# Moving the residual modulation of the MoE layer (XR affine and its row spreads) from before the expert loop to the kernel tail, with the tail's PSUM banks reassigned

A Trainium2 kernel in raw Bass, reviewed for correctness before it was run.

## The reference

~~~python
import jax, jax.numpy as jnp
from jax import lax
import numpy as np
D_MODEL = 1024
BATCH = 1
SEQ = 512
DEPTH = 2
GRID_W = 64
CTX_LEN = 256
N_MIXERS = 2
HEAD_DIM = 64
N_Q_HEADS = D_MODEL // HEAD_DIM
N_KV_HEADS = N_Q_HEADS // 4
GQA_GROUP = N_Q_HEADS // N_KV_HEADS
Q_DIM = N_Q_HEADS * HEAD_DIM
KV_DIM = N_KV_HEADS * HEAD_DIM
WINDOW = 128
ATTN_BLOCK = 128
ROPE_THETA = 10000.0
ROPE_AXIS_DIM = HEAD_DIM // 2
CONV_WIDTH = 3
D_FF_DENSE = 2816
N_EXPERTS = 8
TOP_K = 2
D_FF_EXPERT = 3584
MOE_BLOCK = 128
LN_EPS = 1e-5
MASK_VALUE = -1e30
DEEPNORM_ALPHA = (2 * DEPTH) ** 0.25
DEEPNORM_BETA = (8 * DEPTH) ** -0.25
N_ATTN_LAYERS = (DEPTH + N_MIXERS - 1) // N_MIXERS
N_CONV_LAYERS = DEPTH // N_MIXERS
N_DENSE_LAYERS = (DEPTH + 1) // 2
N_MOE_LAYERS = DEPTH // 2
kernel_name = 'hybrid_window_gqa_shortconv_moe_dit'
def layer_norm(x, g, b):
    xf = x.astype(jnp.float32)
    mu = xf.mean(-1, keepdims=True)
    var = jnp.square(xf - mu).mean(-1, keepdims=True)
    return ((xf - mu) * lax.rsqrt(var + LN_EPS) * g.astype(jnp.float32) + b.astype(jnp.float32)).astype(x.dtype)
def axial_rope_tables(rows_count, dtype):
    rows = jnp.repeat(jnp.arange(rows_count, dtype=jnp.float32), GRID_W)
    cols = jnp.tile(jnp.arange(GRID_W, dtype=jnp.float32), rows_count)
    inv_freq = ROPE_THETA ** (-jnp.arange(0, ROPE_AXIS_DIM, 2, dtype=jnp.float32) / ROPE_AXIS_DIM)
    ar = rows[:, None] * inv_freq
    ac = cols[:, None] * inv_freq
    ang = jnp.concatenate([ar, ar, ac, ac], axis=-1)
    return jnp.cos(ang).astype(dtype), jnp.sin(ang).astype(dtype)
def apply_rope(x, cos, sin):
    xr = x.reshape(x.shape[:-1] + (2, 2, ROPE_AXIS_DIM // 2))
    rot = jnp.stack([-xr[..., 1, :], xr[..., 0, :]], axis=-2).reshape(x.shape)
    return x * cos[:, None, :] + rot * sin[:, None, :]
def sink_softmax(logits, sink):
    m = jnp.maximum(logits.max(-1, keepdims=True), sink)
    p = jnp.exp(logits - m)
    return p / (p.sum(-1, keepdims=True) + jnp.exp(sink - m))
def windowed_latent_attention(q, k, v, k_ctx, v_ctx, sink):
    B, S = q.shape[:2]
    n_ctx = k_ctx.shape[1]
    n_blocks = S // ATTN_BLOCK
    span = ATTN_BLOCK + 2 * WINDOW
    pad = ((0, 0), (WINDOW, WINDOW), (0, 0), (0, 0))
    k_pad = jnp.pad(k, pad)
    v_pad = jnp.pad(v, pad)
    scale = HEAD_DIM ** -0.5
    def block(i):
        s0 = i * ATTN_BLOCK
        qb = lax.dynamic_slice_in_dim(q, s0, ATTN_BLOCK, axis=1)
        kb = lax.dynamic_slice_in_dim(k_pad, s0, span, axis=1)
        vb = lax.dynamic_slice_in_dim(v_pad, s0, span, axis=1)
        q_pos = s0 + jnp.arange(ATTN_BLOCK)
        k_pos = s0 - WINDOW + jnp.arange(span)
        valid = (jnp.abs(q_pos[:, None] - k_pos[None, :]) <= WINDOW) & (k_pos >= 0) & (k_pos < S)
        s_win = jnp.einsum('bqkgd,bnkd->bkgqn', qb, kb).astype(jnp.float32) * scale
        s_win = jnp.where(valid, s_win, MASK_VALUE)
        s_ctx = jnp.einsum('bqkgd,bckd->bkgqc', qb, k_ctx).astype(jnp.float32) * scale
        probs = sink_softmax(jnp.concatenate([s_ctx, s_win], axis=-1), sink)
        o = (jnp.einsum('bkgqc,bckd->bqkgd', probs[..., :n_ctx], v_ctx.astype(jnp.float32))
             + jnp.einsum('bkgqn,bnkd->bqkgd', probs[..., n_ctx:], vb.astype(jnp.float32)))
        return o.astype(q.dtype)
    out = lax.map(block, jnp.arange(n_blocks))
    return jnp.moveaxis(out, 0, 1).reshape(B, S, Q_DIM)
def context_attention(q, k, v, sink):
    B, C = q.shape[:2]
    s = jnp.einsum('bqkgd,bckd->bkgqc', q, k).astype(jnp.float32) * HEAD_DIM ** -0.5
    o = jnp.einsum('bkgqc,bckd->bqkgd', sink_softmax(s, sink), v.astype(jnp.float32))
    return o.astype(q.dtype).reshape(B, C, Q_DIM)
def attention_mixer(h, hc, w_qkv, w_o, sinks, cos, sin, update_ctx):
    B, S, _ = h.shape
    C = hc.shape[1]
    q, k, v = jnp.split(h @ w_qkv, [Q_DIM, Q_DIM + KV_DIM], axis=-1)
    q = apply_rope(q.reshape(B, S, N_Q_HEADS, HEAD_DIM), cos, sin).reshape(B, S, N_KV_HEADS, GQA_GROUP, HEAD_DIM)
    k = apply_rope(k.reshape(B, S, N_KV_HEADS, HEAD_DIM), cos, sin)
    v = v.reshape(B, S, N_KV_HEADS, HEAD_DIM)
    if update_ctx:
        q_c, k_c, v_c = jnp.split(hc @ w_qkv, [Q_DIM, Q_DIM + KV_DIM], axis=-1)
    else:
        k_c, v_c = jnp.split(hc @ w_qkv[:, Q_DIM:], [KV_DIM], axis=-1)
    k_c = k_c.reshape(B, C, N_KV_HEADS, HEAD_DIM)
    v_c = v_c.reshape(B, C, N_KV_HEADS, HEAD_DIM)
    sink = sinks.astype(jnp.float32).reshape(N_KV_HEADS, GQA_GROUP, 1, 1)
    out = windowed_latent_attention(q, k, v, k_c, v_c, sink) @ w_o
    out_c = None
    if update_ctx:
        q_c = q_c.reshape(B, C, N_KV_HEADS, GQA_GROUP, HEAD_DIM)
        out_c = context_attention(q_c, k_c, v_c, sink) @ w_o
    return out, out_c
def short_conv_mixer(h, w_in, conv_w, w_out):
    S = h.shape[1]
    b_gate, c_gate, val = jnp.split(h @ w_in, 3, axis=-1)
    u = c_gate * val
    half = CONV_WIDTH // 2
    u_pad = jnp.pad(u, ((0, 0), (half, half), (0, 0)))
    y = sum(conv_w[j] * u_pad[:, j:j + S] for j in range(CONV_WIDTH))
    return (b_gate * y) @ w_out
def swiglu(h, w1, w3, w2):
    return (jax.nn.silu(h @ w1) * (h @ w3)) @ w2
def moe_swiglu(h, w_router, w1, w3, w2):
    T, D = h.shape
    logits = (h @ w_router).astype(jnp.float32)
    top_logit, top_e = lax.top_k(logits, TOP_K)
    gates = jax.nn.softmax(top_logit, axis=-1)
    e_flat = top_e.reshape(-1).astype(jnp.int32)
    tok_flat = jnp.repeat(jnp.arange(T, dtype=jnp.int32), TOP_K)
    g_flat = gates.reshape(-1)
    order = jnp.argsort(e_flat)
    e_s, tok_s, g_s = e_flat[order], tok_flat[order], g_flat[order]
    counts = jnp.zeros((N_EXPERTS,), jnp.int32).at[e_flat].add(1)
    starts = jnp.cumsum(counts) - counts
    padded = (counts + MOE_BLOCK - 1) // MOE_BLOCK * MOE_BLOCK
    pends = jnp.cumsum(padded)
    pstarts = pends - padded
    dest = pstarts[e_s] + jnp.arange(T * TOP_K, dtype=jnp.int32) - starts[e_s]
    n_blocks = -(-(T * TOP_K) // MOE_BLOCK) + N_EXPERTS
    n_rows = n_blocks * MOE_BLOCK
    row_tok = jnp.full((n_rows,), T, jnp.int32).at[dest].set(tok_s)
    row_gate = jnp.zeros((n_rows,), jnp.float32).at[dest].set(g_s)
    block_e = jnp.minimum(jnp.searchsorted(pends, jnp.arange(n_blocks, dtype=jnp.int32) * MOE_BLOCK, side='right'), N_EXPERTS - 1)
    h_pad = jnp.concatenate([h, jnp.zeros((1, D), h.dtype)], axis=0)
    xb = h_pad[row_tok].reshape(n_blocks, MOE_BLOCK, D)
    def expert_block(args):
        xblk, e = args
        return swiglu(xblk, w1[e], w3[e], w2[e])
    yb = lax.map(expert_block, (xb, block_e)).reshape(n_rows, D)
    y = jax.ops.segment_sum(yb * row_gate[:, None], row_tok, num_segments=T + 1)
    return y[:T].astype(h.dtype)
def setup_inputs(seed: int = 0) -> dict:
    key = jax.random.key(seed)
    ks = jax.random.split(key, 22)
    D = D_MODEL
    def nrm(k, shape, scale):
        return jax.random.normal(k, shape, jnp.float32) * scale
    return {
        'x': nrm(ks[0], (BATCH, SEQ, D), 1.0),
        'c': nrm(ks[1], (BATCH, D), 1.0),
        'ctx': nrm(ks[2], (BATCH, CTX_LEN, D), 1.0),
        'c_ctx': nrm(ks[3], (D,), 1.0),
        'w_mod': nrm(ks[4], (DEPTH, D, 6 * D), 0.5 * D ** -0.5),
        'b_mod': nrm(ks[5], (DEPTH, 6 * D), 0.01),
        'ln_g': 1.0 + nrm(ks[6], (DEPTH, 2, D), 0.02),
        'ln_b': nrm(ks[7], (DEPTH, 2, D), 0.02),
        'attn_w_qkv': nrm(ks[8], (N_ATTN_LAYERS, D, Q_DIM + 2 * KV_DIM), D ** -0.5),
        'attn_w_o': nrm(ks[9], (N_ATTN_LAYERS, Q_DIM, D), Q_DIM ** -0.5 * DEEPNORM_BETA),
        'attn_sink': nrm(ks[10], (N_ATTN_LAYERS, N_Q_HEADS), 0.5),
        'conv_w_in': nrm(ks[11], (N_CONV_LAYERS, D, 3 * D), D ** -0.5),
        'conv_w': nrm(ks[12], (N_CONV_LAYERS, CONV_WIDTH, D), CONV_WIDTH ** -0.5),
        'conv_w_out': nrm(ks[13], (N_CONV_LAYERS, D, D), D ** -0.5 * DEEPNORM_BETA),
        'ffn_w1': nrm(ks[14], (N_DENSE_LAYERS, D, D_FF_DENSE), D ** -0.5),
        'ffn_w3': nrm(ks[15], (N_DENSE_LAYERS, D, D_FF_DENSE), D ** -0.5),
        'ffn_w2': nrm(ks[16], (N_DENSE_LAYERS, D_FF_DENSE, D), D_FF_DENSE ** -0.5 * DEEPNORM_BETA),
        'moe_router': nrm(ks[17], (N_MOE_LAYERS, D, N_EXPERTS), D ** -0.5),
        'moe_w1': nrm(ks[18], (N_MOE_LAYERS, N_EXPERTS, D, D_FF_EXPERT), D ** -0.5),
        'moe_w3': nrm(ks[19], (N_MOE_LAYERS, N_EXPERTS, D, D_FF_EXPERT), D ** -0.5),
        'moe_w2': nrm(ks[20], (N_MOE_LAYERS, N_EXPERTS, D_FF_EXPERT, D), D_FF_EXPERT ** -0.5 * DEEPNORM_BETA),
    }
def reference(x, c, ctx, c_ctx, w_mod, b_mod, ln_g, ln_b, attn_w_qkv, attn_w_o, attn_sink,
              conv_w_in, conv_w, conv_w_out, ffn_w1, ffn_w3, ffn_w2,
              moe_router, moe_w1, moe_w3, moe_w2):
    B, S, D = x.shape
    ROWS = S // GRID_W
    cos, sin = axial_rope_tables(ROWS, x.dtype)
    silu_c = jax.nn.silu(c)
    silu_cc = jax.nn.silu(c_ctx)
    xc = ctx
    for i in range(DEPTH):
        mi = i // N_MIXERS
        fi = i // 2
        is_attn = i % N_MIXERS == 0
        is_dense = i % 2 == 0
        update_ctx = any(j % N_MIXERS == 0 for j in range(i + 1, DEPTH))
        sh1, sc1, g1, sh2, sc2, g2 = jnp.split((silu_c @ w_mod[i] + b_mod[i])[:, None, :], 6, axis=-1)
        h = x * (1 + sc1) + sh1
        if is_attn or update_ctx:
            csh1, csc1, cg1, csh2, csc2, cg2 = jnp.split(silu_cc @ w_mod[i] + b_mod[i], 6)
            hc = xc * (1 + csc1) + csh1
        if is_attn:
            mix, mix_c = attention_mixer(h, hc, attn_w_qkv[mi], attn_w_o[mi], attn_sink[mi], cos, sin, update_ctx)
        else:
            mix = short_conv_mixer(h, conv_w_in[mi], conv_w[mi], conv_w_out[mi])
            mix_c = short_conv_mixer(hc, conv_w_in[mi], conv_w[mi], conv_w_out[mi]) if update_ctx else None
        x = layer_norm(DEEPNORM_ALPHA * x + g1 * mix, ln_g[i, 0], ln_b[i, 0])
        if update_ctx:
            xc = layer_norm(DEEPNORM_ALPHA * xc + cg1 * mix_c, ln_g[i, 0], ln_b[i, 0])
        h = x * (1 + sc2) + sh2
        if update_ctx:
            hc = xc * (1 + csc2) + csh2
        if is_dense:
            ff = swiglu(h, ffn_w1[fi], ffn_w3[fi], ffn_w2[fi])
            ff_c = swiglu(hc, ffn_w1[fi], ffn_w3[fi], ffn_w2[fi]) if update_ctx else None
        else:
            tokens = h.reshape(-1, D)
            n_c = 0
            if update_ctx:
                n_c = hc.shape[0] * hc.shape[1]
                tokens = jnp.concatenate([hc.reshape(-1, D), tokens], axis=0)
            y_all = moe_swiglu(tokens, moe_router[fi], moe_w1[fi], moe_w3[fi], moe_w2[fi])
            ff = y_all[n_c:].reshape(h.shape)
            ff_c = y_all[:n_c].reshape(hc.shape) if update_ctx else None
        x = layer_norm(DEEPNORM_ALPHA * x + g2 * ff, ln_g[i, 1], ln_b[i, 1])
        if update_ctx:
            xc = layer_norm(DEEPNORM_ALPHA * xc + cg2 * ff_c, ln_g[i, 1], ln_b[i, 1])
    return x
_drawn_inputs = setup_inputs
def setup_inputs(seed=0):
    import zlib
    import numpy as np
    out = dict(_drawn_inputs(seed))
    spreads = {}
    factors = {'ctx': 6.689, 'c_ctx': 3.238, 'b_mod': 6.411, 'attn_sink': 64.0}
    for name, (base, spread) in spreads.items():
        noise = np.random.default_rng([zlib.crc32(name.encode()), seed]).standard_normal(out[name].shape)
        drawn = base * np.exp(spread * noise) if base else spread * noise
        out[name] = __import__('jax').numpy.asarray(drawn.astype(out[name].dtype))
    for name, factor in factors.items():
        out[name] = (out[name] * factor).astype(out[name].dtype)
    return out
~~~

## The kernel before

This version passed the check below.

Parts that the change does not touch are left out, as marked.

~~~python
from contextlib import ExitStack, contextmanager
import concourse.bass as bass
from concourse import mybir
F32 = mybir.dt.float32
F32R = mybir.dt.float32r
I32 = mybir.dt.int32
U32 = mybir.dt.uint32
ALU = mybir.AluOpType
ACT = mybir.ActivationFunctionType
AX = mybir.AxisListType
P = 128
D = 1024
KD = D // P
T = 512
CTX = 256
HD = 64
NH = 16
NKV = 4
FF = 2816
NE = 8
FE = 3584
UNIT = 2048
BLK = 128
NBLK = T // BLK
WIN = 3 * BLK
NKEY = CTX + WIN
FF_PARTS = (8, 6, 8)
GROUPS = FE // 512
CAP = 256
MAX_OVER = 2 * T // (CAP + 1)
N_ROWS = (NE + MAX_OVER) * CAP
PIECE = 32
PIECE_MAX = 64
PIECE_ROWS = N_ROWS
PIECE_AREA = PIECE + PIECE_MAX
PIECE_STORES = 6
ALL_ZEROED = 16 * (N_ROWS + MAX_OVER * CAP) // P
ALPHA = 4 ** 0.25
EPS = 1e-5
SCALE = HD ** -0.5
MASKED = -1e30
DOWN6 = ([0, 1], [2, 3, 4], [5, 6, 7])
NPAIR = NBLK * NH // 2
CTX0, CTX1, LEFT, MID, RIGHT = range(5)
SEGMENTS = [
# ... lines 46 to 48 left out
N_PRE = sum(n * b for _, n, b in SEGMENTS)
PLAN = [
# ... lines 51 to 54 left out
NORMS = {"o": 1, "dn2": 2, "co": 3}
MOD_A = 8
MOD_E = 12
MOD_B = 4
N_MODB = 7
MOD_AT = {"dn0": 0, "up1": 1, "dn1": 2, "up2": 3, "up2b": 4, "co": 5}
SM = {}
# ... lines 62 to 66 left out
N_SM = _o
RC = {"ones": (0, 128), "upper": (128, 256), "iota": (256, 264), "base": (264, 272)}
N_RC = 272
# ... lines 70 to 96 left out
def program(nc, small, xT_in, ctxT_in, rope, maskin, rconst, lnrow, w_mod, w_pre, w_moe, out):
    with ExitStack() as ctx:
        def sem(name):
            return ctx.enter_context(nc.semaphore(name))
# ... lines 101 to 115 left out
        RAWU = [put(f"raw_pair{q}", [P, 2, KD, 256], F32) for q in range(2)]
        RAW = [RAWU[i // 2][:, i % 2].rearrange("p k n -> p (k n)") for i in range(4)]
        o_hi = cur[0]
        HI = [put(f"hi{i}", [P, UNIT], F32R) for i in range(3)]
        o_lo = cur[0]
        LO = [put(f"lo{i}", [P, UNIT], F32R) for i in range(3)]
        o_xz = cur[0]
        XZ = put("xz", [P, KD, T], F32)
        o_ah = cur[0]
        AH = put("ah", [P, KD, T], F32R)
        o_al = cur[0]
        AL = put("al", [P, KD, T], F32R)
        o_small = cur[0]
        SMALL = put("small", [P, N_SM], F32)
        HF = put("hf", [P, 2, PIECE_MAX], F32, o_small + 4 * SM["bmod"][0])
        assert 2 * PIECE_MAX <= SM["bmod"][1] - SM["bmod"][0]
        MOD = put("mod", [P, 2, 2 * 48], F32)
        COEF = put("coef", [P, 4, 4, KD], F32)
        CG = put("cg", [P, KD], F32)
        SILC = put("silc", [P, KD, 2], F32)
        IDR = put("idr", [P, P], F32R)
        NRM = put("nrm", [P, NH], F32)
        NM = put("nm", [P, NH], F32)
        LSUM = put("lsum", [P, NH], F32)
        ES = put("es", [P, NH], F32)
        RS = put("rs", [P, NH], F32)
        NSINK = put("nsink", [P, NH], F32)
        CWG = put("cwg", [P, 3, 2], F32)
        cur[0] = (cur[0] + 63) // 64 * 64
        r2 = cur[0]
        Q = put("q", [P, KD, T], F32, r2)
        CX = put("cx", [P, KD, CTX], F32, r2)
        K = put("k", [P, 2, T], F32, r2 + 16384)
        V = put("v", [P, NBLK, 256], F32, r2 + 20480)
        KC = put("kc", [P, 2, CTX], F32, r2 + 24576)
        VC = put("vc", [P, 2, 256], F32, r2 + 26624)
        MASK = put("mask", [P, 2 * BLK], F32R, r2 + 28672)
        PR = [put(f"pr{i}", [P, NKEY], F32, r2 + 29696 + 2560 * i) for i in range(4)]
        NT = [put(f"nt{i}", [P, 2, BLK], F32, r2 + 39936 + 1024 * i) for i in range(2)]
        PTS = [put(f"pts{i}", [P, 10, BLK], F32, r2 + 41984 + 5120 * i) for i in range(2)]
        RROW = [put(f"rrow{i}", [P, 2, BLK], F32, r2 + 52224 + 1024 * i) for i in range(2)]
        SA = put("sa", [P, NH], F32, r2 + 54272)
        o = r2 + 47104
        CXH = put("cxh", [P, KD, CTX], F32R, o)
        CXL = put("cxl", [P, KD, CTX], F32R, o + 8192)
        COS = put("cos", [P, T], F32, o + 16384)
        SIN = put("sin", [P, T], F32, o + 18432)
        ROT = put("rot", [P, T], F32, o + 20480)
        MASKF = put("maskf", [P, 2 * BLK], F32, o + 22528)
        FH = put("fh", [P, KD, T], F32R, r2)
        FL = put("fl", [P, KD, T], F32R, r2 + 16384)
        SG = [put(f"sg{i}", [P, T], F32, r2 + 32768 + 2048 * i) for i in range(2)]
        CS = put("cs", [P, 2, T], F32, r2 + 32768)
        UP = put("up", [P, 2, T + 2], F32, r2 + 36864)
        YC = put("yc", [P, 2, T], F32, r2 + 40992)
        o = limit // 32 * 32 - 18432
        ZS = put("zs", [P, T], F32, r2 + 62784)
        QS = put("qs", [P, T], F32, r2 + 64832)
        MOM = put("mom", [P, 2, NBLK], F32, o + 4096)
        MSQ = put("msq", [P, NBLK], F32, o + 4160)
        VAR = put("var", [P, NBLK], F32, o + 4192)
        RSTD = put("rstd", [P, NBLK], F32, o + 4224)
        SHIFTS = put("shifts", [P, NBLK], F32, o + 4256)
        SQ = [put(f"sq{i}", [P, T], F32, o + 10240 + 2048 * i) for i in range(2)]
        TMP = [put(f"tmp{i}", [P, T], F32, o + 14336 + 2048 * i) for i in range(2)]
        TM2 = put("tm2", [P, 2, T], F32, o + 14336)
        assert r2 + 47104 + 28672 <= limit and r2 + 45152 <= o
        HT = put("ht", [P, 4, D], F32, o_al)
        XTH = put("xth", [P, KD, CAP], F32R, o_xz)
        XTL = put("xtl", [P, KD, CAP], F32R, o_xz + 8192)
        XR = put("xr", [P, 4, D], F32, r2)
        RAW += [put(f"raw{i}", [P, UNIT], F32, r2 + 16384 + 8192 * (i - 4)) for i in (4, 5)]
        XG = put("xg", [P, 2, D], F32, r2 + 32768)
        HH = put("hh", [P, 2, CAP], F32R, r2 + 40960)
        HL = put("hl", [P, 2, CAP], F32R, r2 + 43008)
        SE = put("se", [P, 2, CAP], F32, r2 + 45056)
        HE = put("he", [P, 2, CAP], F32, r2 + 47104)
        HIA = put("hia", [P, 2, KD, 256], F32R, o_hi)
        LOA = put("loa", [P, 2, KD, 256], F32R, o_lo)
        HIB = put("hib", [P, 2, KD, 256], F32R, o_ah)
        LOB = put("lob", [P, 2, KD, 256], F32R, o_al)
        HI5 = put("hi5", [P, UNIT], F32R, r2 + 49152)
        LO5 = put("lo5", [P, UNIT], F32R, r2 + 57344)
        RT = put("rt", [P, N_RC], F32, r2 + 45088)
        ZT = put("zt", [P, 512], F32, o_hi + 22528)
        WRA = put("wra", [P, KD, NE + 1], F32, r2 + 62784)
        WRB = put("wrb", [P, KD, NE], F32, r2 + 63072)
        WSUM = put("wsum", [P, 2 * NE], F32, r2 + 63328)
        CSB = put("csb", [P, 2 * NE], F32, r2 + 63392)
        ZL = put("zl", [P, 4 * (NE + 1) + 4], F32, r2 + 63456)
        MP = [put(f"mp{i}", [P, 512], F32, o_lo + 16384 + 2048 * i) for i in range(4)]
        MP += [put(f"mp{i}", [P, 512], F32, o_hi + 18432 + 2048 * (i - 4)) for i in (4, 5)]
        SILP = put("silp", [P, KD, 32], F32, o_hi + 16384)
        SEL = put("sel", [P, 2], F32, o_hi + 17408)
        RAWM = put("rawm", [P, UNIT], F32, r2 + 46176)
        MSB = put("msb", [P, 2 * MOD_B, 256], F32, r2 + 54368)
        o = r2 + 65536
        LG = put("lg", [P, 4, NE], F32, o + 1088)
        MX = put("mx", [P, 4, 8], F32, o + 1216)
        IX = put("ix", [P, 4, 8], U32, o + 1344)
        IXF = put("ixf", [P, 4, 2], F32, o + 1472)
        OH = put("oh", [P, 2, 4, NE], F32, o + 1504)
        MM = put("mm", [P, 4, NE], F32, o + 1760)
        DD = put("dd", [P, 4, 4], F32, o + 1888)
        PB = put("pb", [P, 4, NE], F32, o + 1952)
        PT1 = put("pt1", [P, 4, NE], F32, o + 2080)
        DF = put("df", [P, 2, 4], F32, o + 2208)
        RF = put("rf", [P, 16], F32, o + 2240)
        OV = put("ov", [P, 3, NE], F32, o + 2304)
        ADJ = put("adj", [P, NE], F32, o + 2400)
        XTF = put("xtf", [P, KD, PIECE_MAX], F32, r2 + 65536)
        OP = put("op", [P, 2, 4, NE], F32, r2 + 65536)
        TTF = put("ttf", [P, NE, GROUPS], F32, r2 + 65792)
        BACK = put("back", [P, 2, 4], U32, o + 2592)
        PIECE_ADD = put("piece_add", [P, NE], F32, o + 2624)
        PIECED = put("pieced", [P, NE], F32, o + 2656)
        INP = put("inp", [P, 4, NE], F32, o + 2688)
        TT = put("tt", [P, NE * GROUPS], I32, o + 2816)
        BEFORE = put("before", [P, NE], F32, o + 3040)
        assert o + 3072 <= r2 + 68608
        YS = put("ys", [P, 2, D], F32, r2 + 68608)
        o = r2 + 68000 // 32 * 32
        DI = put("di", [P, 2, 4], U32, o)
        GA = put("ga", [P, 2, 4], F32, o + 32)
        RI = put("ri", [P, 16], I32, o + 64)
        assert o + 128 <= limit
        LNR = put("lnr", [P, 2, D], F32, base)
        G2R = put("g2r", [P, D], F32, base + 8192)
        DG = put("dg", [P, KD, P], F32, base + 12288)
        YG = [[put(f"yg{i}{c}", [P, D], F32, base + 16384 + 8192 * i + 4096 * c) for c in range(2)] for i in range(4)]
        ZF = [put(f"zf{i}", [P, D], F32, base + 49152 + 4096 * i) for i in range(4)]
        JUNK = [put(f"junk{i}", [P, D], F32, base + 65536 + 8704 * i) for i in range(2)]
        DGA = put("dga", [P, 8, P], F32, base + 69632)
        ST = put("st", [P, 2, 4], F32, base + 73728)
        STV = put("stv", [P, 4], F32, base + 73760)
        STR = put("str", [P, 4], F32, base + 73792)
        SQM = put("sqm", [P, 4], F32, base + 73856)
        PS = ctx.enter_context(nc.psum_tensor("ps", [P, 8, 512], F32))
        xg_d = nc.dram_tensor("dispatched_x", [N_ROWS, D], F32).ap()
        yg_d = nc.dram_tensor("expert_y", [N_ROWS + NE * PIECE_AREA, D], F32).ap()
# ... lines 256 to 283 left out
        mask_ready, pos_full, gate_in, gate_exp = map(sem, ("choice_ready", "pos_full", "gate_in", "gate_exp"))
        wra_ready, wsum_ready, spread_full, ht_ready, xr_ready = map(sem, (
            "router_scaled", "router_sums", "affine_rows_full", "ht_ready", "xr_ready"))
        tr_full, tr_free = sem("rows_full"), sem("rows_free")
        dest_ready, routed, back_ready = sem("dest_ready"), sem("routed"), sem("gather_rows_ready")
# ... lines 289 to 295 left out
        y_done, pool_turn = sem("expert_y_done"), sem("pool_turn")
        dg_ready, g2_full, g2_ready = sem("dg_ready"), sem("g2_full"), sem("g2_ready")
        yg_in = [sem(f"yg_in{i}") for i in range(4)]
        dga_ready, y_mixed, zf_ready, st_ready, n_ready = map(sem, (
            "gate_diag_ready", "y_mixed", "zf_ready", "st_ready", "n_ready"))
        v_ready, sdf_ready, out_ready, out_done = map(sem, ("v_ready", "sdf_ready", "out_ready", "out_done"))
# ... lines 302 to 304 left out
        ident = sm("ident")
        mean_w = sm("mean")
        bmod = sm("bmod").rearrange("p (v t) -> p v t", v=2)
        lng = sm("lng").rearrange("p (s k) -> p s k", s=4)
# ... lines 309 to 313 left out
        PSF = PS[:, :, :].rearrange("p b n -> p (b n)")
        def raw8(s):
            return RAW[s][:].rearrange("p (k n) -> p k n", k=KD)
        HALF = T // 2
# ... lines 318 to 328 left out
        WHERE = {0: (0, 0), 1: (1, 1), 2: (2, 3), 3: (3, 4), 4: (5, 2), 5: (4, 5)}
        READER = {0: 0, 1: 0, 2: 1, 3: 1, 4: 2, 5: 3}
        HI_OF = {0: HIA[:, 0], 1: HIA[:, 1], 2: HIB[:, 0], 3: HIB[:, 1], 4: HI[2][:].rearrange("p (k n) -> p k n", k=KD),
                 5: HI5[:].rearrange("p (k n) -> p k n", k=KD)}
        LO_OF = {0: LOA[:, 0], 1: LOA[:, 1], 2: LOB[:, 0], 3: LOB[:, 1], 4: LO[2][:].rearrange("p (k n) -> p k n", k=KD),
                 5: LO5[:].rearrange("p (k n) -> p k n", k=KD)}
        RAW_TURN = {("raw", r): 1 for r in range(6)}
        XT_ORDER = (0, 1, 3, 2)
# ... lines 337 to 368 left out
        ROWS_AT = 2816
# ... lines 370 to 375 left out
        def attention_act(act, first_done):
            act.preload_act_table(ACT.Exp)
            for s in range(1, NPAIR + 4):
                p = s - 2
                if 0 <= p < NPAIR:
                    act.wait_ge(pt_full, turns_before(p) + 1)
                    if p >= 2:
                        act.wait_ge(av_done, p - 1)
                    act.activation(PTS[p % 2][:, 0:4, :], turned(0, 4), ACT.Copy).then_inc(pta_ready, 1)
                q = s - 1
                if q < NPAIR:
# ... lines 387 to 397 left out
                if q % 2 and q >= 3 and (q - 3) // 2 < NPAIR // 2:
                    t = (q - 3) // 2
                    if q >= NPAIR:
                        act.wait_ge(rb_full, 1)
                    act.activation(RROW[t % 2][:], rows_view(), ACT.Copy).then_inc(rrow_ready, 1)
                if s % 2 and s >= 5:
                    t = (s - 5) // 2
                    act.wait_ge(nt_ready, t + 1)
                    act.activation(AH[batch_at(t)], NT[t % 2][:], ACT.Copy).then_inc(oh_ready, 1)
        def attention_dve(dve, tn, late):
            def link(ins):
# ... lines 409 to 630 left out
        def _(pool):
# ... lines 632 to 670 left out
            for i in range(4):
                pool.wait_ge(ht_ready, i + 1)
                for c in range(2):
                    pool.indirect_dma_start(xg_d[:, :], bass.IndirectOffsetOnAxis(ap=DI[:, c, i:i + 1], axis=0),
# ... lines 675 to 716 left out
        def _(act):
            t = Turns()
            def full_split(r, h):
                act.wait_ge(raw_loaded[r], t.n(("raw", r)) * 16)
                act.wait_ge(unit_done[h], t.n(("hs", h)))
                act.activation(HI[h][:], RAW[r][:], ACT.Copy).then_inc(hi_ready[h], 1)
            def done(h):
                act.wait_ge(unit_done[h], t.n(("ud", h)) + 1)
# ... lines 725 to 738 left out
            act.activation(SILP[:, :, 0:2], sm("cc").rearrange("p (k v) -> p k v", v=2), ACT.Silu).then_inc(silc_ready, 1)
            act.activation(IDR[:], ident, ACT.Copy).then_inc(idr_ready, 1)
            def mod_row(p):
                act.wait_ge(raw_used[2 * (p % 2) + 1], 2 + p // 2)
                act.activation(MP[p][:], PS[:, p, :], ACT.Copy).then_inc(mrow_ready, 1)
            for p in range(MOD_A // 2):
                mod_row(p)
# ... lines 746 to 748 left out
            def mod_part(e):
                act.wait_ge(raw_used[3], 4 + e)
                act.wait_ge(mod_full, 1)
                act.activation(MP[e][:], PS[:, 6, :], ACT.Copy).then_inc(mrow_ready, 1)
            def scale_x(stage, h, k):
                at = half_cols(h)
# ... lines 755 to 766 left out
            for k in range(KD):
                act.activation(XZ[:, k, :], XZ[:, k, :], ACT.Copy, scale=ALPHA).then_inc(alpha_done, 1)
            for r in (2, 3):
                t.skip(("raw", r), MOD_E // 2)
            act.wait_ge(mask_in, 16)
            act.activation(MASK[:], MASKF[:], ACT.Copy).then_inc(idr_ready, 1)
            def deviation(n):
                act.wait_ge(var_ready, n)
# ... lines 775 to 778 left out
            def modulated(stage, h, k):
# ... lines 780 to 785 left out
                act.wait_ge(t_ready, n + k + 1)
                act.activation(AH[:, k, at], TMP[k % 2][:, at], ACT.Copy).then_inc(ah_ready, 1)
            def normalised(stage):
                n = 2 * (stage - 1)
# ... lines 790 to 807 left out
            def high(j):
                r, h = WHERE[j]
                act.wait_ge(raw_loaded[r], t.n(("raw", r)) * 16)
                act.activation(HI_OF[j], raw8(r), ACT.Copy).then_inc(hi_ready[h], 1)
            def gated_tile(b, n, at):
                act.activation(SG[b][:], PS[:, 2 * b, :], ACT.Silu).then_inc(sg_ready, 1)
                act.wait_ge(f_ready, n)
                act.activation(FH[:, at, :].rearrange("p o n -> p (o n)"), TMP[b][:], ACT.Copy).then_inc(fh_ready, 1)
            fl = {"n": 0, "part": 0}
            for name, count, svs in PLAN:
# ... lines 818 to 843 left out
                if name == "conv":
                    def gate_tiles():
                        act.activation(CS[:], PS[:, 0:2, :], ACT.Copy).then_inc(cs_ready, 1)
                    def conv_tiles(i, at):
                        act.wait_ge(yc_ready, i + 1)
                        act.activation(FH[:, at, :], TM2[:], ACT.Copy).then_inc(fh_ready, 1)
                    done(0)
                    gate_tiles()
# ... lines 852 to 880 left out
                for j, h in enumerate(svs):
# ... lines 882 to 897 left out
                    if name == "kv" and j == 0:
                        act.activation(KC[:].rearrange("p a n -> p (a n)"), PS[:, 2, :], ACT.Copy).then_inc(kv_ready, 1)
                        mod_part(0)
                    if name == "kv" and j == 1:
                        act.activation(VC[:].rearrange("p a n -> p (a n)"), PS[:, 3, :], ACT.Copy).then_inc(kv_ready, 1)
                        act.wait_ge(kv_ready, 2)
                        act.sem_inc(pair_free[1], 1)
                        act.activation(V[:].rearrange("p (b a) n -> p b (a n)", b=2), PS[:, 4:6, :],
                                       ACT.Copy).then_inc(kv_ready, 1)
                        act.wait_ge(kv_ready, 3)
                        act.sem_inc(pair_free[2], 1)
# ... lines 909 to 917 left out
            for i in range(4):
                act.wait_ge(tr_full, i + 1)
                act.activation(XR[:, i, :].rearrange("p (b n) -> p b n", b=2), PS[:, 2 + 2 * (i % 2):4 + 2 * (i % 2), :],
                               ACT.Identity, bias=SHIFTS[:, i:i + 1], scale=RSTD[:, i:i + 1]).then_inc(tr_free, 1)
            act.wait_ge(gate_in, 1)
# ... lines 923 to 929 left out
            def hidden(q):
                act.wait_ge(ht_full, t.n("ht"))
                act.activation(HH[:].rearrange("p a n -> p (a n)"), PS[:, 2 * q, :], ACT.Copy)
                act.activation(HF[:], PS[:, 2 * q, :].rearrange("p (k n) -> p k n", k=2)[:, :, P:P + PIECE_MAX],
                               ACT.Copy).then_inc(hh_ready, 1)
            def token_tiles(i):
                q = XT_ORDER[i]
                act.wait_ge(xt_full, t.n("xt"))
                act.activation(XTH[:, 2 * q:2 * q + 2, :].rearrange("p k n -> p (k n)"), PS[:, q, :], ACT.Copy)
                act.activation(XTF[:, 2 * q:2 * q + 2, :],
                               PS[:, q, :].rearrange("p (k n) -> p k n", k=2)[:, :, P:P + PIECE_MAX],
                               ACT.Copy).then_inc(xth_ready, 1)
            def result(r):
                act.wait_ge(y_full, r)
                act.wait_ge(ys_free, r)
                act.activation(YS[:, 0, :].rearrange("p (b n) -> p b n", b=2), PS[:, 4:6, :], ACT.Copy).then_inc(ys_a, 1)
            def group(upto=None):
                silu(0)
# ... lines 948 to 985 left out
            n_over = act.value_load(RI[0:1, 11:12], min_val=0, max_val=MAX_OVER)
            with act.If(n_over > 0):
                with t.loop(act, n_over, turn_e) as x:
                    for j in range(5):
                        high(j)
                    for i in range(4):
                        token_tiles(i)
                    with t.loop(act, GROUPS - 1, turn):
                        group()
                    last_group(x + (NE + 1))
            act.preload_act_table(ACT.Sqrt)
            act.wait_ge(dg_ready, 1)
            for i in range(4):
                for c in range(2):
                    ins = act.activation(DGA[:, 2 * i + c, :], ident, ACT.Copy, scale=GA[:, c, i:i + 1])
            ins.then_inc(dga_ready, 1)
            act.wait_ge(g2_full, 1)
            act.activation(G2R[:].rearrange("p (b n) -> p b n", b=2), PS[:, 0:2, :], ACT.Copy).then_inc(g2_ready, 1)
            for i in range(4):
                act.wait_ge(zf_ready, i + 1)
                act.activation(JUNK[0][:], ZF[i][:], ACT.Copy, scale=1.0 / D, accum_out=ST[:, 0, i:i + 1]).then_inc(st_ready, 1)
                act.activation(JUNK[1][:], ZF[i][:], ACT.Square, scale=D ** -0.5, accum_out=ST[:, 1, i:i + 1]).then_inc(st_ready, 1)
                act.wait_ge(v_ready, i + 1)
                act.activation(STR[:, i:i + 1], STV[:, i:i + 1], ACT.Sqrt).then_inc(sdf_ready, 1)
        @block.vector
        def _(dve):
            t = Turns()
            def step(ins):
                ins.then_inc(dve_step, 1)
                dve.wait_ge(dve_step, t.n("step"))
            def split(r, h):
                dve.wait_ge(hi_ready[h], t.n(("hs", h)))
                dve.tensor_tensor(LO[h][:], RAW[r][:], HI[h][:].bitcast(F32), ALU.subtract).then_inc(raw_used[r], 1)
            def done(h):
                dve.wait_ge(unit_done[h], t.n(("ud", h)) + 1)
# ... lines 1021 to 1091 left out
            def router_weights():
                def spread(i):
                    return COEF[:, 3, i, :].rearrange("p (k o) -> p k o", o=1).to_broadcast([P, KD, NE])
                dve.memset(WRA[:, :, NE:NE + 1], 1.0 / D)
                dve.tensor_tensor(WRA[:, :, 0:NE], wr, spread(0), ALU.mult).then_inc(wra_ready, 1)
                step(dve.tensor_tensor(WRB[:], wr, spread(1), ALU.mult))
                dve.wait_ge(wra_ready, 1)
                dve.tensor_reduce(WSUM[:, 0:NE], WRA[:, :, 0:NE].rearrange("p k e -> p e k"), AX.X, ALU.add)
# ... lines 1100 to 1407 left out
            dve.tensor_tensor(DD[:, 0, :], MX[:, :, 1], MX[:, :, 0], ALU.subtract).then_inc(gate_in, 1)
            def affine_tile(dst, i, first, second):
                src = XR[:, i, :].rearrange("p (b n) -> p b n", b=2)
                d = dst[:, i, :].rearrange("p (b n) -> p b n", b=2)
                step(dve.tensor_tensor(d, src, PS[:, first:first + 2, :], ALU.mult))
                return dve.tensor_tensor(d, d, PS[:, second:second + 2, :], ALU.add)
            def row_tile(i):
                dve.wait_ge(tr_free, i + 1)
                affine_tile(HT, i, 0, 6).then_inc(ht_ready, 1)
            dve.wait_ge(spread_full, 2)
            row_tile(0)
            dve.wait_ge(pos_full, 1)
# ... lines 1420 to 1458 left out
            step(dve.tensor_scalar(BEFORE[:], BEFORE[:], float(GROUPS), 1.0, ALU.mult, ALU.add))
            step(dve.tensor_tensor(TT[:].rearrange("p (e g) -> p e g", e=NE), TTF[:],
                                   BEFORE[:].rearrange("p (e o) -> p e o", o=1).to_broadcast([P, NE, GROUPS]), ALU.add))
            step(dve.memset(BEFORE[:], 0.0))
            dve.sem_inc(routed, 1)
            step(dve.tensor_tensor(PIECE_ADD[:], PIECE_ADD[:], PIECED[:], ALU.mult))
            step(dve.tensor_tensor(INP[:], INP[:], by_expert(PIECE_ADD[:]), ALU.mult))
            step(dve.tensor_tensor(PB[:], PB[:], INP[:], ALU.add))
            for c in range(2):
                ins = dve.tensor_tensor(OP[:, c], OH[:, c], PB[:], ALU.mult)
            step(ins)
            step(dve.tensor_reduce(DF[:], OP[:], AX.X, ALU.add))
            dve.tensor_copy(BACK[:], DF[:]).then_inc(back_ready, 1)
            dve.wait_ge(gate_exp, 1)
            step(dve.tensor_scalar(DD[:, 2, :], DD[:, 1, :], 1.0, None, ALU.add))
            step(dve.reciprocal(GA[:, 0, :], DD[:, 2, :]))
            step(dve.tensor_tensor(GA[:, 1, :], DD[:, 1, :], GA[:, 0, :], ALU.mult))
            dve.wait_ge(spread_full, 4)
            dve.wait_ge(ht_ready, 4)
            for i in range(4):
                ins = affine_tile(XR, i, 2, 4)
            ins.then_inc(xr_ready, 1)
            def gated(q):
                dve.wait_ge(se_ready, t.n("se"))
                dve.tensor_tensor(HE[:], SE[:], up_view(q, 1), ALU.mult).then_inc(he_ready, 1)
            def hidden(q):
                dve.wait_ge(hh_ready, t.n("hh"))
                dve.tensor_tensor(HL[:].rearrange("p a n -> p (a n)"), PS[:, 2 * q, :],
                                  HH[:].rearrange("p a n -> p (a n)").bitcast(F32), ALU.subtract).then_inc(hl_ready, 1)
            def token_tiles(i):
                q = XT_ORDER[i]
                dve.wait_ge(xth_ready, t.n("xth"))
                dve.tensor_tensor(XTL[:, 2 * q:2 * q + 2, :].rearrange("p k n -> p (k n)"), PS[:, q, :],
                                  XTH[:, 2 * q:2 * q + 2, :].rearrange("p k n -> p (k n)").bitcast(F32),
                                  ALU.subtract).then_inc(xtl_ready, 1)
            def result(r):
                dve.wait_ge(y_full, r)
                dve.wait_ge(ys_free, r)
                dve.tensor_copy(YS[:, 1, :].rearrange("p (b n) -> p b n", b=2), PS[:, 6:8, :]).then_inc(ys_b, 1)
# ... lines 1498 to 1535 left out
                group(e + 1)
            with t.loop(dve, GROUPS - 1, turn):
                group()
            last_group(NE)
            n_over = dve.value_load(RI[0:1, 11:12], min_val=0, max_val=MAX_OVER)
            with dve.If(n_over > 0):
                with t.loop(dve, n_over, turn_e) as x:
                    for j in range(4):
                        low_part(j)
                    for i in range(4):
                        token_tiles(i)
                    with t.loop(dve, GROUPS - 1, turn):
                        group()
                    last_group(x + (NE + 1))
            for k in range(KD):
                ins = dve.tensor_scalar(DG[:, k, :], ident, MOD[:, 0, 88 + k:89 + k], float(D), ALU.mult, ALU.mult)
            ins.then_inc(dg_ready, 1)
            fs = sem("final_step")
            fn = [0]
            def fstep(ins):
                fn[0] += 1
                ins.then_inc(fs, 1)
                dve.wait_ge(fs, fn[0])
            def mixed(i):
                dve.wait_ge(y_mixed, i + 1)
                b = (2 * i + 2) % 8
                z = ZF[i][:].rearrange("p (b n) -> p b n", b=2)
                fstep(dve.tensor_tensor(z, PS[:, b:b + 2, :], G2R[:].rearrange("p (b n) -> p b n", b=2), ALU.mult))
                dve.tensor_tensor(ZF[i][:], ZF[i][:], XR[:, i, :], ALU.add).then_inc(zf_ready, 1)
            def variance(i):
                at = slice(i, i + 1)
                dve.wait_ge(st_ready, 2 * i + 2)
                fstep(dve.tensor_tensor(SQM[:, at], ST[:, 0, at], ST[:, 0, at], ALU.mult))
                dve.scalar_tensor_tensor(out=STV[:, at], in0=ST[:, 1, at], scalar=EPS, in1=SQM[:, at], op0=ALU.add,
                                         op1=ALU.subtract).then_inc(v_ready, 1)
            def centred(i):
                dve.scalar_tensor_tensor(out=ZF[i][:], in0=ZF[i][:], scalar=ST[:, 0, i:i + 1], in1=LNR[:, 0, :],
                                         op0=ALU.subtract, op1=ALU.mult).then_inc(n_ready, 1)
            def scaled(i):
                at = slice(i, i + 1)
                dve.wait_ge(sdf_ready, i + 1)
                fstep(dve.reciprocal(STR[:, at], STR[:, at]))
                dve.wait_ge(n_ready, i + 1)
                dve.scalar_tensor_tensor(out=ZF[i][:], in0=ZF[i][:], scalar=STR[:, at], in1=LNR[:, 1, :],
                                         op0=ALU.mult, op1=ALU.add).then_inc(out_ready, 1)
            dve.wait_ge(g2_ready, 1)
            dve.wait_ge(lnr_in, 16)
            for i in range(5):
# ... lines 1584 to 1590 left out
        def _(pe):
# ... lines 1592 to 1672 left out
            def half_stats(stage, h):
# ... lines 1674 to 1677 left out
                for col, src in ((0, ZS), (1, QS)):
                    for b in range(2):
                        at = 4 * h + 2 * col + b
                        ins = pe.matmul(PS[:, 7, at:at + 1], src[:, (2 * h + b) * BLK:(2 * h + b + 1) * BLK], mean_w[:, 0:1],
                                        start=True, stop=True, skip_group_check=True)
                ins.then_inc(stats_full, 1)
# ... lines 1684 to 1714 left out
            def last_stats():
                def squares(src, last):
                    for b in range(NBLK):
                        at = (NE + 1) * NBLK + b
                        ins = pe.matmul(PS[:, 7, at:at + 1], src[:, b * BLK:(b + 1) * BLK], mean_w[:, 0:1],
                                        start=False, stop=last, skip_group_check=True)
                    return ins
# ... lines 1722 to 1729 left out
            def mod_batch(n):
# ... lines 1731 to 1736 left out
                for c in range(2 * MOD_B):
                    at = (n % 2) * MOD_B + c // 2
                    ins = pe.matmul(PS[:, 7, c:c + 1], MSB[:, at, (c % 2) * P:(c % 2 + 1) * P], mean_w[:, 0:1],
                                    start=True, stop=True, skip_group_check=True)
                ins.then_inc(mod_full, 1)
# ... lines 1742 to 1870 left out
            def rows(i):
# ... lines 1872 to 1880 left out
                ins.then_inc(tr_full, 1)
            def spread(bank, which):
                for k in range(KD):
                    ins = pe.matmul(PS[:, bank + k // 4, (k % 4) * P:(k % 4 + 1) * P],
                                    COEF[:, 3, which, k:k + 1].to_broadcast([P, P]), ident, start=True, stop=True,
                                    skip_group_check=True)
                ins.then_inc(spread_full, 1)
            rows(0)
            pair(0)
            spread(0, 0)
            pe.wait_ge(shift_ready, 5)
            spread(6, 1)
            pe.wait_ge(tr_free, 1)
            pe.wait_ge(mask_ready, 1)
            for i in range(4):
                for j in range(i + 1):
                    pe.matmul(PS[:, 2, 8 * i:8 * i + 8], ones if j < i else upper, MM[:, j, :], start=(j == 0),
                              stop=(j == i), skip_group_check=True)
            for j in range(4):
                ins = pe.matmul(PS[:, 2, 32:40], ones, MM[:, j, :], start=(j == 0), stop=(j == 3),
                                skip_group_check=True)
            ins.then_inc(pos_full, 1)
            for i in range(1, 4):
                rows(i)
            pe.wait_ge(tr_free, 4)
            spread(2, 2)
            spread(4, 3)
            pe.wait_ge(xr_ready, 1)
            pe.wait_ge(routed, 1)
            def arrived(j):
                r, _ = WHERE[j]
                pe.wait_ge(raw_used[r], t.n(("raw", r)) + 1)
            def token_tiles(i):
                q = XT_ORDER[i]
                for k in (2 * q, 2 * q + 1):
                    for s in range(2):
                        ins = pe.transpose(PS[:, q, (k % 2) * CAP + s * P:(k % 2) * CAP + (s + 1) * P],
                                           XG[:, s, k * P:(k + 1) * P], ident)
                ins.then_inc(xt_full, 1)
            def piece_up(q, m):
                outs = PS[:, 2 * q + 1, :].rearrange("p (a n) -> p a n", a=2)
                wide = 2 * m
                for k in range(KD):
                    for j in range(P // m):
                        ins = pe.matmul(outs[m * j:m * (j + 1), :, 0:wide], XTF[:, k, 0:m],
# ... lines 1926 to 2032 left out
                with pe.If(kind == 2):
                    expert(1, r, e < NE - 1, PIECE_MAX)
                t.at = dict(saved)
                with pe.If(kind > 2):
                    expert(2, r, e < NE - 1)
            pe.wait_ge(xg_in, 16)
            for i in range(4):
                token_tiles(i)
            with t.loop(pe, NE, times(turn, GROUPS)) as e:
                by_count(e, e + 1)
            n_over = pe.value_load(RI[0:1, 11:12], min_val=0, max_val=MAX_OVER)
            with pe.If(n_over > 0):
                with t.loop(pe, n_over, times(turn, GROUPS)) as x:
                    pe.wait_ge(xg_in, x * 16 + 16 * (NE + 1))
                    for i in range(4):
                        token_tiles(i)
                    expert(2, x + (NE + 1), None)
            pe.wait_ge(dg_ready, 1)
            for k in range(KD):
                ins = pe.matmul(PS[:, k // 4, (k % 4) * P:(k % 4 + 1) * P], mean_w, DG[:, k, :], start=True, stop=True,
                                skip_group_check=True)
            ins.then_inc(g2_full, 1)
            pe.wait_ge(dga_ready, 1)
            for i in range(4):
                pe.wait_ge(yg_in[i], 32)
                if i == 3:
                    pe.wait_ge(g2_ready, 1)
                for b in range(2):
                    for c in range(2):
                        ins = pe.matmul(PS[:, (2 * i + 2) % 8 + b, :], DGA[:, 2 * i + c, :],
                                        YG[i][c][:, 512 * b:512 * b + 512], start=(c == 0), stop=(c == 1),
                                        skip_group_check=True)
                ins.then_inc(y_mixed, 1)
def kernel(**inputs):
    import numpy as np
    import concourse.bacc as _bacc
    from concourse.bass_utils import run_bass_kernel_spmd as _run
    f = np.float32
    a = {k: np.asarray(v) for k, v in inputs.items()}
    def cols(w):
        return w.reshape(KD, P, -1, 256).transpose(2, 1, 0, 3).reshape(-1, P, UNIT)
    order = [8 * kp + 4 * h + g for kp in range(2) for g in range(4) for h in range(2)]
    feat = np.concatenate([np.arange(h * HD, (h + 1) * HD) for h in order])
    mods = np.concatenate([cols(a["w_mod"][0]), cols(a["w_mod"][1])])
    wqkv = a["attn_w_qkv"][0]
    split = {
        "kv": cols(wqkv[:, D:]), "q": cols(wqkv[:, :D][:, feat]), "o": cols(a["attn_w_o"][0][feat]),
# ... lines 2080 to 2127 left out
    rope = np.concatenate([np.tile(np.cos(ang), (2, 1)), np.tile(np.sin(ang) * sign, (2, 1))], axis=1).astype(f)
# ... lines 2129 to 2147 left out
    args = [nc.dram_tensor(k, v.shape, F32, kind="ExternalInput").ap() for k, v in arrays.items()]
    args.append(nc.dram_tensor("out", (1, T, D), F32, kind="ExternalOutput").ap())
# ... lines 2150 to 2153 left out
~~~

## The change

The second half of the row modulation, which scales and shifts the normalised rows in XR for the final residual, is not needed until the expert results are combined. The change takes its two `spread` broadcasts and four `affine_tile` passes off the path between routing and the first expert, so the tensor engine can start transposing tokens as soon as routing is done and the first rows have arrived. The broadcasts go to PSUM banks 0 to 3 after the last expert, the gate row goes to banks 4 and 5, and the four combined row tiles rotate through banks 6-7, 0-1, 2-3 and 4-5. XR is then finished while the scalar engine prepares the gate diagonals.

~~~diff
--- before.py
+++ after.py
@@ -999,9 +999,9 @@
                 for c in range(2):
                     ins = act.activation(DGA[:, 2 * i + c, :], ident, ACT.Copy, scale=GA[:, c, i:i + 1])
             ins.then_inc(dga_ready, 1)
             act.wait_ge(g2_full, 1)
-            act.activation(G2R[:].rearrange("p (b n) -> p b n", b=2), PS[:, 0:2, :], ACT.Copy).then_inc(g2_ready, 1)
+            act.activation(G2R[:].rearrange("p (b n) -> p b n", b=2), PS[:, 4:6, :], ACT.Copy).then_inc(g2_ready, 1)
             for i in range(4):
                 act.wait_ge(zf_ready, i + 1)
                 act.activation(JUNK[0][:], ZF[i][:], ACT.Copy, scale=1.0 / D, accum_out=ST[:, 0, i:i + 1]).then_inc(st_ready, 1)
                 act.activation(JUNK[1][:], ZF[i][:], ACT.Square, scale=D ** -0.5, accum_out=ST[:, 1, i:i + 1]).then_inc(st_ready, 1)
@@ -1472,13 +1472,8 @@
             dve.wait_ge(gate_exp, 1)
             step(dve.tensor_scalar(DD[:, 2, :], DD[:, 1, :], 1.0, None, ALU.add))
             step(dve.reciprocal(GA[:, 0, :], DD[:, 2, :]))
             step(dve.tensor_tensor(GA[:, 1, :], DD[:, 1, :], GA[:, 0, :], ALU.mult))
-            dve.wait_ge(spread_full, 4)
-            dve.wait_ge(ht_ready, 4)
-            for i in range(4):
-                ins = affine_tile(XR, i, 2, 4)
-            ins.then_inc(xr_ready, 1)
             def gated(q):
                 dve.wait_ge(se_ready, t.n("se"))
                 dve.tensor_tensor(HE[:], SE[:], up_view(q, 1), ALU.mult).then_inc(he_ready, 1)
             def hidden(q):
@@ -1549,17 +1544,21 @@
                     last_group(x + (NE + 1))
             for k in range(KD):
                 ins = dve.tensor_scalar(DG[:, k, :], ident, MOD[:, 0, 88 + k:89 + k], float(D), ALU.mult, ALU.mult)
             ins.then_inc(dg_ready, 1)
+            dve.wait_ge(spread_full, 4)
+            for i in range(4):
+                ins = affine_tile(XR, i, 0, 2)
+            ins.then_inc(xr_ready, 1)
             fs = sem("final_step")
             fn = [0]
             def fstep(ins):
                 fn[0] += 1
                 ins.then_inc(fs, 1)
                 dve.wait_ge(fs, fn[0])
             def mixed(i):
                 dve.wait_ge(y_mixed, i + 1)
-                b = (2 * i + 2) % 8
+                b = (2 * i + 6) % 8
                 z = ZF[i][:].rearrange("p (b n) -> p b n", b=2)
                 fstep(dve.tensor_tensor(z, PS[:, b:b + 2, :], G2R[:].rearrange("p (b n) -> p b n", b=2), ALU.mult))
                 dve.tensor_tensor(ZF[i][:], ZF[i][:], XR[:, i, :], ALU.add).then_inc(zf_ready, 1)
             def variance(i):
@@ -1902,11 +1901,8 @@
             ins.then_inc(pos_full, 1)
             for i in range(1, 4):
                 rows(i)
             pe.wait_ge(tr_free, 4)
-            spread(2, 2)
-            spread(4, 3)
-            pe.wait_ge(xr_ready, 1)
             pe.wait_ge(routed, 1)
             def arrived(j):
                 r, _ = WHERE[j]
                 pe.wait_ge(raw_used[r], t.n(("raw", r)) + 1)
@@ -2046,21 +2042,25 @@
                     pe.wait_ge(xg_in, x * 16 + 16 * (NE + 1))
                     for i in range(4):
                         token_tiles(i)
                     expert(2, x + (NE + 1), None)
+            spread(0, 2)
+            spread(2, 3)
             pe.wait_ge(dg_ready, 1)
+            pe.wait_ge(dga_ready, 1)
             for k in range(KD):
-                ins = pe.matmul(PS[:, k // 4, (k % 4) * P:(k % 4 + 1) * P], mean_w, DG[:, k, :], start=True, stop=True,
+                ins = pe.matmul(PS[:, 4 + k // 4, (k % 4) * P:(k % 4 + 1) * P], mean_w, DG[:, k, :], start=True, stop=True,
                                 skip_group_check=True)
             ins.then_inc(g2_full, 1)
-            pe.wait_ge(dga_ready, 1)
             for i in range(4):
                 pe.wait_ge(yg_in[i], 32)
+                if i == 1:
+                    pe.wait_ge(xr_ready, 1)
                 if i == 3:
                     pe.wait_ge(g2_ready, 1)
                 for b in range(2):
                     for c in range(2):
-                        ins = pe.matmul(PS[:, (2 * i + 2) % 8 + b, :], DGA[:, 2 * i + c, :],
+                        ins = pe.matmul(PS[:, (2 * i + 6) % 8 + b, :], DGA[:, 2 * i + c, :],
                                         YG[i][c][:, 512 * b:512 * b + 512], start=(c == 0), stop=(c == 1),
                                         skip_group_check=True)
                 ins.then_inc(y_mixed, 1)
 def kernel(**inputs):
~~~

## The check

The check is the build for the chip, then a run in the instruction-level simulator with its race detector on. The run must end, and the outputs must be finite and agree with the reference within bounds. The ways it can end:

A. it passes
B. a data race: two accesses to the same memory (SBUF, PSUM or DRAM) that nothing orders, a PSUM bank conflict among them
C. a semaphore race: a wait that different increments can meet, or an increment or clear that is not ordered with a wait and can change what the wait sees
D. deadlock or hang: instructions wait on each other for ever, whether the build finds the cycle, the simulator stops, or the run times out
E. NaN or inf turns up in an output or on the way
F. wrong values: finite, but they differ from the reference by more than the check allows
G. a read of memory that was never written or still holds another tile's data, or an access out of bounds
H. the build refuses the kernel: no space, an operand or instruction that the hardware rules do not allow, or a check of the builder such as low-precision accumulation
I. the chip stops the program with an error

## The review, before the run

**Tail PSUM banks**
- `spread(0, 2)` and `spread(2, 3)` run with no wait. Banks 0-3 were last read by the SiLU, `gated` and `hidden` steps of the last group. PE should need HL (`hl_ready`) for its last down products. `token_tiles` in the overflow loop already rewrites these banks with only an `xg_in` wait. Looks safe.
- The gate row in banks 4-5: the previous reader is ACT's `result`, which precedes DGA on ACT. `pe.wait_ge(dga_ready, 1)` now stands before the write. Safe.
- `(2 * i + 6) % 8` gives 6, 0, 2, 4 on both PE and DVE. Banks 6-7 were read by DVE before `dg_ready`. Banks 0-3 are guarded by `xr_ready` at i == 1, and banks 4-5 by `g2_ready` at i == 3. Safe.

**Counts and cycles**
- `spread_full` still reaches 4 and `xr_ready` reaches 1.
- DVE's tail affine needs only PE's spreads, and those need nothing from the DVE tail. ACT needs `dg_ready` and then `g2_full`. No cycle is visible.
- `affine_tile` uses `step`, whose count now continues after dynamic loops, where the older tail used `fstep`. No visible loop body calls `step`, so the count should hold. A hidden waiter on `xr_ready` before the experts would hang.

**Data kept longer**
- XR occupies r2 to r2+16384. RAW[4] starts at r2+16384, and the old tail also needed XR to survive the experts. COEF and `ident` lie outside the expert overlays. Arithmetic is unchanged.
- The dropped `ht_ready` wait on DVE is covered by DVE order and the long chain in between.

**What the removed early wait also ordered (least trusted)**

`pe.wait_ge(xr_ready, 1)` did more than protect banks 2-5. DVE raised `xr_ready` after all its routing arithmetic. That held back PE's first token transposes, hence `xt_full`, hence ACT's first write of XTF.

XTF is `[P, KD, PIECE_MAX]` F32 at r2+65536, which is 8·64·4 = 2048 bytes, up to r2+67584. With o = r2+65536 it lies over:
- OP: o to o+256, the same bytes as `XTF[:, 0]`.
- OH: o+1504 to o+1760.
- DD: o+1888 to o+1952.
- PB: o+1952 to o+2080.

PE now waits for `tr_free`, `routed` and `xg_in`. DVE issues `dve.sem_inc(routed, 1)` before it finishes with these tiles. After it come:
- `PB[:], PB[:], INP[:], ALU.add`
- `OP[:, c], OH[:, c], PB[:], ALU.mult`
- the reduction of OP into DF
- after `gate_exp`, the write of `DD[:, 2, :]` and the reads of DD for GA

ACT's `token_tiles(0)` waits for `xt_full` and writes `XTF[:, 0:2, :]`, over OP. The q = 1 tile writes o+512 to o+1024. The q = 3 tile writes o+1536 to o+2048, over OH, DD and PB.

ACT's visible waits do not close this. `high(j)` waits for weight loads, and `gate_in` precedes the DVE work. The later `xtl_ready` orders PE's use, not ACT's XTF write. The load behind `xg_in` needs the scattered rows, whose inputs (DI, HT) were ready earlier. Even if hidden pool code waited for `back_ready`, the DD operations come after that signal.

The dispatch DMAs probably take longer than a dozen small DVE instructions, so values may come out right. That is timing, not order. A detector that follows semaphores should report ACT's write of XTF against DVE's accesses to OP, OH, PB or DD.

SE over RT is safe: PE's up products should need `xtl_ready`, which DVE raises after this work.

Chances: A 13%, B 75%, C 1%, D 5%, E 1%, F 3%, G 1%, H 1%, I 0%.

Forecast: B

## The result

The version failed with a data race.

~~~text
RaceCondition: Single-core race (core 0)
WRITE(xtf_164) without proper synchronization with prior op READ(dd_157) which is Activation instruction #432, but this WRITE is only synchronized with Activation instructions through #431.
Prior Instruction I-2355 : ACT Activation wait:S[gate_in]>=1 out=[dt.float32@dd_157_set+4:[[16, 128], [1, 4]]] in=[dt.float32@dd_157_set:[[16, 128], [1, 4]], 0, 1, 0] func=ActivationFunctionType.Exp  update:S[gate_exp]++1
Current Instruction I-2374 : ACT Activation out=[dt.float32@xtf_164_set+384:[[512, 128], [1, 128]]] in=[dt.float32@ps_set+1664:[[4096, 128], [256, 2], [1, 64]], 0, 1, 0] func=ActivationFunctionType.Copy  update:S[xth_ready]++1
~~~

## The repair

A later version passed the same check. Against the failing version:

~~~diff
--- before.py
+++ after.py
@@ -1462,23 +1462,23 @@
             step(dve.memset(BEFORE[:], 0.0))
             dve.sem_inc(routed, 1)
             step(dve.tensor_tensor(PIECE_ADD[:], PIECE_ADD[:], PIECED[:], ALU.mult))
             step(dve.tensor_tensor(INP[:], INP[:], by_expert(PIECE_ADD[:]), ALU.mult))
             step(dve.tensor_tensor(PB[:], PB[:], INP[:], ALU.add))
             for c in range(2):
                 ins = dve.tensor_tensor(OP[:, c], OH[:, c], PB[:], ALU.mult)
             step(ins)
             step(dve.tensor_reduce(DF[:], OP[:], AX.X, ALU.add))
-            dve.tensor_copy(BACK[:], DF[:]).then_inc(back_ready, 1)
+            step(dve.tensor_copy(BACK[:], DF[:]))
             dve.wait_ge(gate_exp, 1)
             step(dve.tensor_scalar(DD[:, 2, :], DD[:, 1, :], 1.0, None, ALU.add))
             step(dve.reciprocal(GA[:, 0, :], DD[:, 2, :]))
-            step(dve.tensor_tensor(GA[:, 1, :], DD[:, 1, :], GA[:, 0, :], ALU.mult))
+            dve.tensor_tensor(GA[:, 1, :], DD[:, 1, :], GA[:, 0, :], ALU.mult).then_inc(back_ready, 1)
             def gated(q):
                 dve.wait_ge(se_ready, t.n("se"))
                 dve.tensor_tensor(HE[:], SE[:], up_view(q, 1), ALU.mult).then_inc(he_ready, 1)
             def hidden(q):
                 dve.wait_ge(hh_ready, t.n("hh"))
                 dve.tensor_tensor(HL[:].rearrange("p a n -> p (a n)"), PS[:, 2 * q, :],
                                   HH[:].rearrange("p a n -> p (a n)").bitcast(F32), ALU.subtract).then_inc(hl_ready, 1)
             def token_tiles(i):
                 q = XT_ORDER[i]
~~~

## Which parts matter

Each of these was run through the same check:

- only the part of the repair at lines 1471 to 1471 (from `dve.tensor_copy(BACK[:], DF[:]).then_inc(back_ready, 1)`) of the failing version: deadlocked ("DeadlockException: Deadlock detected! / simulate(): machine quiescent with 21 timeline(s) still parked — deadlock: /   core 0 I-1176: parked on SemWait { wait: SyncWait { sync_type: semaphore, id: 223, ant_name: Some("ys_a"), wait_mode: sem_ge_reg, wait_value: None, wait_reg: Some("Pool_tmp_1172") }, receive_overhead_ns: 8 }")
- only the part of the repair at lines 1475 to 1475 (from `step(dve.tensor_tensor(GA[:, 1, :], DD[:, 1, :], GA[:, 0, :], ALU.mult`) of the failing version: failed with a data race, as before

## Why

**The fault.** The change deletes `pe.wait_ge(xr_ready, 1)` from in front of the first token transposes on PE. That wait did more than guard PSUM banks 2 to 5. In the passing version DVE ran `dve.wait_ge(gate_exp, 1)`, then the DD and GA arithmetic, then the four `affine_tile(XR, i, 2, 4)` passes, and only then raised `xr_ready`. PE transposed after that, and ACT wrote XTF after `xt_full`. So ACT's Exp, which raises `gate_exp`, and every DVE use of DD were ordered ahead of the XTF writes.

**The overlap.** XTF starts at r2+65536 and is 8·64·4 = 2048 bytes per partition. With o = r2+65536, DD holds o+1888 to o+1952. The tool names a write at `xtf_164_set+384`, which is 128 elements long and so covers bytes 1536 to 2048. Element 384 is 6·64, so k is 6 and 7, and q is 3. The source `ps_set+1664` is 3·512+128, which is bank 3. With `XT_ORDER = (0, 1, 3, 2)` that is the call with i = 2. Its bytes cover all of DD.

**The message.** The prior operation is ACT's Exp, reading DD[:, 0] and writing DD[:, 1] at `dd_157_set+4`. It is Activation #432, and the XTF write is synchronised only through #431. That fits a wait that remained, `pe.wait_ge(tr_free, 4)`. ACT raises `tr_free` for the fourth time just before `act.wait_ge(gate_in, 1)` in code order, ahead of the Exp. Both operations are on ACT, but the detector wants a completion it can follow, and program order alone did not satisfy it. If orderings carry through chains, the DVE operations after the `gate_exp` wait are unordered too. Were any of them ordered ahead of the write, the Exp would be as well.

The same write also covers part of OH and PB, and the first one (q = 0) covers OP. Those were not reported. This fits `back_ready`, raised after their last use, already lying upstream of the XTF writes.

**The repair.** `back_ready` now fires from the last GA multiply, after the `gate_exp` wait and the last use of DD. The BACK copy becomes a `step`, so its completion is still known before `back_ready` rises. The next holder of the DD bytes therefore waits for the Exp and all gate arithmetic. This is a real ordering and does not merely silence the check.

**The parts.**
- Line 1475 alone leaves the early increment on the BACK copy. A wait for 1 still passes early, and the race stays as before.
- Line 1471 alone removes the only visible increment of `back_ready`. In code order DVE's routing arithmetic should have raised it before the expert loop. The printed parked wait is on `ys_a`, which ACT raises in `result(r)`, after the token tiles and the expert products. So that waiter appears to stand downstream of the missing signal.

Both lines are needed, and they are the whole repair. The step count stays balanced: one `step` is added and one removed.

**Not settled.** The waiter on `back_ready` is in left-out lines. That it lies upstream of the XTF writes is inferred from the passing repair. Putting a PE wait on a signal raised after the GA multiply, before the first token transposes, should also serve; not run.

## On a chip

Possibly, by timing: if ACT's third token tile landed before DVE had finished with DD, the gates would be computed from token values and the output would be silently wrong, and the Trainium skill ("Trainium Architecture — The Big Picture") calls unsynchronised access to one memory by independent engines a real hazard. The reported pair itself is less likely to do harm, since the skill's TensorE page ("TensorE: Matmul & The Clock Gate") gives ScalarE a strict FIFO queue, and the load behind `xg_in` and the PE transposes come before the write. No chip run is shown.

## The review in hindsight

The review chose B and named the cause. The deciding step was to ask what else the deleted wait had ordered: "`pe.wait_ge(xr_ready, 1)` did more than protect banks 2-5". It then computed XTF's bytes against DD's, and placed the third token tile at "o+1536 to o+2048". It also foresaw that a hidden wait on `back_ready` would not help, because "the DD operations come after that signal". The repair moves exactly that signal.

One flaw is real. It expected "ACT's write of XTF against DVE's accesses to OP, OH, PB or DD". The pair reported is ACT against ACT: the Exp between `gate_in` and `gate_exp` reads DD. The visible `gate_exp` wait implies such an instruction, and the review did not count ACT's own read as a party. OP, OH and PB were not reported. The DVE uses of DD after the `gate_exp` wait were not printed either, but by the argument above they were unordered, as the review said.

## What to carry to other kernels

When a wait is moved or removed, list everything its signal stood behind, not only the buffer it is named after. Then check each overlay whose next writer relied on that chain, with byte ranges. Count accesses by the writing engine itself as well: the detector here did not accept program order between two ACT instructions. When a signal is moved later to restore order, move its increment as a whole: here adding the later one alone still raced, and removing the early one alone deadlocked. Check too that the completion of its old producer is still known.
